# A change to a kernel

A Trainium2 kernel in Tile for eight cores. Each change is traced through the code before it is run; then its result is given, and at the end why.

## The inputs

From the reference program:

~~~python
D_MODEL = 1024
BATCH = 1
SEQ = 1024
DEPTH = 1
CHUNK = 64
GMLP_BLOCK = 128
GMLP_WIDTH = D_MODEL
GMLP_GROUPS = 8
GMLP_GROUP_DIM = GMLP_WIDTH // GMLP_GROUPS
CONV_WIDTH = D_MODEL
CONV_K = 3
PEER_HEADS = 8
PEER_KEY_DIM = 256
PEER_HALF = PEER_KEY_DIM // 2
PEER_N_KEYS = 128
PEER_N_EXPERTS = PEER_N_KEYS * PEER_N_KEYS
PEER_TOPK = 16
PEER_TOKEN_BLOCK = 128
IN_COLS = 2 * GMLP_WIDTH + 3 * CONV_WIDTH + 2 * D_MODEL
DEEPNORM_ALPHA = (2.0 * DEPTH) ** 0.25
DEEPNORM_BETA = (8.0 * DEPTH) ** -0.25
LN_EPS = 1e-5
kernel_name = "hybrid_gmlp_shortconv_peer_deepnorm_adaln"
_drawn_inputs = setup_float32
def setup_float32(seed: int = 0) -> dict:
    key = jax.random.key(0)
    ks = jax.random.split(key, 24)
    nrm = lambda k, shape, s: jax.random.normal(k, shape, jnp.float32) * s
    L, D = DEPTH, D_MODEL
    gate_bias = jnp.concatenate([jnp.zeros((2 * D,)), jnp.ones((D,))] * 2)
    return {
        "x": nrm(ks[0], (BATCH, SEQ, D), 1.0),
        "c": nrm(ks[1], (BATCH, D), 1.0),
        "w_cond": nrm(ks[2], (L, D, 6 * D), 0.5 * D ** -0.5),
        "b_cond": gate_bias[None] + nrm(ks[3], (L, 6 * D), 0.02),
        "w_in": nrm(ks[4], (L, D, IN_COLS), D ** -0.5),
        "gmlp_ln_g": 1.0 + nrm(ks[5], (L, GMLP_WIDTH), 0.05),
        "gmlp_ln_b": nrm(ks[6], (L, GMLP_WIDTH), 0.02),
        "w_spatial": nrm(ks[7], (L, GMLP_GROUPS, GMLP_BLOCK, GMLP_BLOCK), GMLP_BLOCK ** -0.5),
        "b_spatial": 1.0 + nrm(ks[8], (L, GMLP_GROUPS, GMLP_BLOCK), 0.1),
        "conv_w": nrm(ks[9], (L, CONV_K, CONV_WIDTH), CONV_K ** -0.5),
        "p_a": nrm(ks[10], (L, GMLP_WIDTH, D), DEEPNORM_BETA * GMLP_WIDTH ** -0.5),
        "p_b": nrm(ks[11], (L, CONV_WIDTH, D), DEEPNORM_BETA * CONV_WIDTH ** -0.5),
        "w_o": nrm(ks[12], (L, D, D), DEEPNORM_BETA * D ** -0.5),
        "ln1_g": 1.0 + nrm(ks[13], (L, D), 0.05),
        "ln1_b": nrm(ks[14], (L, D), 0.02),
        "w_q_peer": nrm(ks[15], (L, D, PEER_HEADS * PEER_KEY_DIM), D ** -0.5),
        "sub_keys": nrm(ks[16], (L, PEER_HEADS, 2, PEER_N_KEYS, PEER_HALF), PEER_HALF ** -0.5),
        "expert_u": nrm(ks[17], (L, PEER_N_EXPERTS, D), D ** -0.5),
        "expert_v": nrm(ks[18], (L, PEER_N_EXPERTS, D), DEEPNORM_BETA),
        "ln2_g": 1.0 + nrm(ks[19], (L, D), 0.05),
        "ln2_b": nrm(ks[20], (L, D), 0.02),
    }
def setup_float32(seed=0):
    import zlib
    import numpy as np
    out = dict(_drawn_inputs(seed))
    spreads = {}
    factors = {'gmlp_ln_b': 4.299, 'ln2_b': 2.951}
    for name, (base, spread) in spreads.items():
        noise = np.random.default_rng([zlib.crc32(name.encode()), seed]).standard_normal(out[name].shape)
        drawn = base * np.exp(spread * noise) if base else spread * noise
        out[name] = __import__('jax').numpy.asarray(drawn.astype(out[name].dtype))
    for name, factor in factors.items():
        out[name] = (out[name] * factor).astype(out[name].dtype)
    return out
def setup_inputs():
    return {k: jnp.asarray(v).astype(jnp.bfloat16) for k, v in setup_float32(0).items()}
~~~

## The kernel

This version passes the check below.

~~~python
import math
from concourse import mybir
import concourse.bass as bass
bf = mybir.dt.bfloat16
f32 = mybir.dt.float32
u32 = mybir.dt.uint32
i32 = mybir.dt.int32
ALU = mybir.AluOpType
AF = mybir.ActivationFunctionType
AX = mybir.AxisListType
RG = [list(range(8))]
CORES = ("core_a", "core_b", "hbm")
ALPHA = 2.0 ** 0.25
EPS = 1e-5
KB = 1024
def input_shard_spec():
    return {
        "x": (None, CORES, None),
        "w_cond": (None, None, CORES),
        "b_cond": (None, CORES),
        "gmlp_ln_g": (None, CORES),
        "gmlp_ln_b": (None, CORES),
        "w_spatial": (None, CORES, None, None),
        "b_spatial": (None, CORES, None),
        "conv_w": (None, None, CORES),
        "w_q_peer": (None, None, CORES),
        "sub_keys": (None, CORES, None, None, None),
        "expert_u": (None, CORES, None),
        "expert_v": (None, CORES, None),
    }
def kernel(tc, ins, outs):
    nc = tc.nc
    out = outs[0]
    V, S, G, T = nc.vector, nc.scalar, nc.gpsimd, nc.tensor
    pid = nc.sync.partition_id()
    with (
        tc.sbuf_pool(name="big", bufs=1) as big,
        tc.sbuf_pool(name="small", bufs=1) as sm,
        tc.psum_pool(name="ps", bufs=1) as ps,
    ):
        def B(name, shape, dt, off):
            return big.tile(shape, dt, name=name, offset=int(off))
        def mm_tile(name="mm"):
            return ps.tile([128, 512], f32, name=name, tag="mm", bufs=4)
        def aux_tile(shape, dt, name="aux"):
            return ps.tile(shape, dt, name=name, tag="aux", bufs=2)
        def dma(o, i):
            return tc.keep_in_program_order(nc.sync.dma_start(out=o, in_=i))
        pin = tc.keep_in_program_order
        class Pinned:
            def __getattr__(self, name):
                return lambda *a, **k: pin(getattr(V, name)(*a, **k))
        PV = Pinned()
        def gate(dst, src):
            tc.keep_in_program_order(G.tensor_copy(dst, src))
        x_own = sm.tile([128, 1024], bf, name="x_own")
        dma(x_own[:], ins["x"][0])
        rows_c = sm.tile([8, 128], bf, name="rows_c")
        dma(rows_c[:], ins["c"][0].rearrange("(k p) -> k p", p=128))
        rows = sm.tile([11, 128], bf, name="rows")
        w_cond = B("w_cond", [128, 8, 768], bf, 174 * KB)
        wc_src = ins["w_cond"][0].rearrange("(k p) c -> p k c", p=128)
        dma(w_cond[:, 0:4, :], wc_src[:, 0:4, :])
        dma(rows[0:6, :], ins["b_cond"][0].rearrange("(k p) -> k p", p=128))
        dma(rows[6:9, :], ins["conv_w"][0])
        dma(rows[9:10, :], ins["gmlp_ln_g"][:])
        dma(rows[10:11, :], ins["gmlp_ln_b"][:])
        dma(w_cond[:, 4:7, :], wc_src[:, 4:7, :])
        dma(w_cond[:, 7:8, :], wc_src[:, 7:8, :])
        w_in = {}
        def load_w(n, sec):
            w_in[n] = B("w_" + n, [128, 8, 128], bf, 160 * KB + 2 * KB * sec)
            return w_in[n], ins["w_in"][0, :, bass.ds(pid * 128 + sec * 1024, 128)].rearrange("(k p) c -> p k c", p=128)
        t_, src_ = load_w("u", 0)
        dma(t_[:], src_)
        wsp = sm.tile([128, 128], bf, name="wsp")
        bs_b = sm.tile([128, 128], bf, name="bs_b")
        pa = B("pa", [128, 8, 1024], bf, 64 * KB)
        pb = B("pb", [128, 8, 1024], bf, 80 * KB)
        wo = B("wo", [128, 8, 1024], bf, 128 * KB)
        iota_p = sm.tile([128, 1], i32, name="iota_p")
        G.iota(iota_p[:], pattern=[[0, 1]], base=0, channel_multiplier=1)
        iota_f = sm.tile([128, 128], bf, name="iota_f")
        G.iota(iota_f[:], pattern=[[1, 128]], base=0, channel_multiplier=0,
               allow_small_or_imprecise_dtypes=True)
        ip_f = sm.tile([128, 1], f32, name="ip_f")
        V.tensor_copy(ip_f[:], iota_p[:])
        ident = sm.tile([128, 128], bf, name="ident")
        V.tensor_scalar(ident[:], iota_f[:], ip_f[:], None, ALU.is_equal)
        neghalf = sm.tile([128, 8], f32, name="neghalf")
        V.memset(neghalf[:], -0.5)
        warm = sm.tile([128, 1], f32, name="warm")
        S.activation(warm[:], neghalf[:, 0:1], AF.Gelu_apprx_tanh)
        def rsqrt(o, var, n, name):
            ve = sm.tile([128, n], f32, name=name + "_ve")
            V.tensor_scalar(ve[:], var, EPS, None, ALU.add)
            G.tensor_tensor(o, ve[:], neghalf[:, 0:n], ALU.pow)
        def ln_aggr(st, name):
            mv = sm.tile([128, 2], f32, name=name + "_mv")
            V.bn_aggr(mv[:], st[:])
            rstd = sm.tile([128, 1], f32, name=name + "_rs")
            rsqrt(rstd[:], mv[:, 1:2], 1, name)
            return mv, rstd
        cTp = aux_tile([128, 8], bf)
        pin(T.transpose(cTp[:], rows_c[:], ident[0:8, 0:8]))
        cT = sm.tile([128, 8], f32, name="cT")
        PV.tensor_copy(cT[:], cTp[:])
        th = sm.tile([128, 8], f32, name="th")
        pin(S.activation(th[:], cT[:], AF.Tanh, scale=0.5))
        sc_f = sm.tile([128, 8], f32, name="sc_f")
        sc_b = sm.tile([128, 8, 2], bf, name="sc_b")
        st0 = sm.tile([128, 2, 6], f32, name="st0")
        for h in range(2):
            PV.bn_stats(st0[:, h, :], x_own[:, h * 512:(h + 1) * 512])
        mv0 = sm.tile([128, 2], f32, name="ln0_mv")
        PV.bn_aggr(mv0[:], st0[:])
        rs0 = sm.tile([128, 1], f32, name="ln0_rs")
        ve0 = sm.tile([128, 1], f32, name="ln0_ve")
        PV.tensor_scalar(ve0[:], mv0[:, 1:2], EPS, None, ALU.add)
        G.tensor_tensor(rs0[:], ve0[:], neghalf[:, 0:1], ALU.pow)
        PV.scalar_tensor_tensor(sc_f[:], th[:], 1.0, cT[:], ALU.add, ALU.mult)
        PV.tensor_copy(sc_b[:, :, 0], sc_f[:])
        PV.tensor_tensor(sc_b[:, :, 1], sc_f[:], sc_b[:, :, 0], ALU.subtract)
        xn = B("xn", [128, 1024], bf, 0)
        PV.tensor_scalar(xn[:], x_own[:], mv0[:, 0:1], rs0[:], ALU.subtract, ALU.mult)
        lnT = sm.tile([128, 8, 128], bf, name="lnT")
        tp = aux_tile([128, 8, 128], bf)
        smallT = sm.tile([128, 11], f32, name="smallT")
        modp = aux_tile([128, 6, 3, 2], f32)
        def mod_part(k0, k1):
            for j in range(6):
                for k in range(k0, k1):
                    pin(T.matmul(modp[:, j, (k0 + 3) // 4, :], lhsT=w_cond[:, k, j * 128:(j + 1) * 128],
                                 rhs=sc_b[:, k, :], start=(k == k0), stop=(k == k1 - 1)))
        mod_part(0, 4)
        for k in range(8):
            pin(T.transpose(tp[:, k, :], xn[:, k * 128:(k + 1) * 128], ident[:]))
        smp = ps.tile([128, 11], bf, name="smp", tag="mm", bufs=4)
        pin(T.transpose(smp[:], rows[:], ident[0:11, 0:11]))
        PV.tensor_copy(lnT[:, 0:4, :], tp[:, 0:4, :])
        PV.tensor_copy(smallT[:], smp[:])
        pin(S.copy(lnT[:, 4:8, :], tp[:, 4:8, :]))
        LNP = [(0, 1), (1, 2), (2, 4), (4, 6), (6, 8)]
        lnh = [B(f"lnT_all{m}", [128, 8, k1 - k0, 128], bf, (128 + 2 * k0) * KB) for m, (k0, k1) in enumerate(LNP)]
        for k0, k1 in ((4, 7), (7, 8)):
            mod_part(k0, k1)
        warm_p = mm_tile("warm_p")
        for _ in range(5):
            pin(T.matmul(warm_p[:], lhsT=ident[:], rhs=xn[:, 0:512], start=True, stop=True))
        mod_s = sm.tile([128, 6], f32, name="mod_s")
        PV.tensor_reduce(mod_s[:], modp[:].rearrange("p j a b -> p j (a b)"), AX.X, ALU.add)
        mod_loc = sm.tile([128, 6], f32, name="mod_loc")
        PV.scalar_tensor_tensor(mod_loc[:], mod_s[:], 0.5, smallT[:, 0:6], ALU.mult, ALU.add)
        mod_all = sm.tile([128, 48], f32, name="mod_all")
        with tc.collective(replica_groups=RG, shared_outs=[t[:] for t in lnh] + [mod_all[:]], sems=6) as cc:
            def gather_ln(m):
                k0, k1 = LNP[m]
                return cc.remote_dma_broadcast_einops(
                    lnh[m][:].rearrange("p r k t -> p r (k t)"),
                    lnT[:, k0:k1, :].rearrange("p k t -> p (k t)"),
                    remote_sem=cc.sems[m], repeat="R p f -> S p R f")
            incs = [gather_ln(0)]
            wc_, wcs_ = load_w("c", 3)
            gate(wc_[0:1, 0, 0:1], lnT[0:1, 0, 0:1])
            dma(wc_[:, 0:4, :], wcs_[:, 0:4, :])
            i1 = cc.remote_dma_broadcast_einops(mod_all[:].rearrange("p (r f) -> p r f", r=8), mod_loc[:],
                                                remote_sem=cc.sems[5], repeat="R p f -> S p R f")
            incs.append(gather_ln(1))
            for m in range(2, 5):
                incs.append(gather_ln(m))
            gate(wc_[0:1, 4, 0:1], mod_loc[0:1, 0:1])
            dma(wc_[:, 4:8, :], wcs_[:, 4:8, :])
            t_, src_ = load_w("v", 1)
            gate(t_[0:1, 0, 0:1], mod_loc[0:1, 0:1])
            dma(t_[:], src_)
            cc.wait_inc(cc.sems[0], incs[0], acquire=[lnh[0][:]])
            cc.wait_inc(cc.sems[5], i1, acquire=[mod_all[:]])
            for m in range(1, 5):
                cc.wait_inc(cc.sems[m], incs[m], acquire=[lnh[m][:]])
        dma(wsp[:], ins["w_spatial"][0, 0])
        dma(bs_b[:], ins["b_spatial"][0].to_broadcast([128, 128]))
        for n, sec in (("z", 4), ("b", 2), ("ga", 5), ("gb", 6)):
            t_, src_ = load_w(n, sec)
            dma(t_[:], src_)
        un = [B(f"un{i}", [128, 1024], bf, 96 * KB + 2 * KB * i) for i in range(16)]
        usrc = ins["expert_u"][0].rearrange("(i p) d -> i p d", p=128)
        pa_src = ins["p_a"][0].rearrange("(k p) c -> p k c", p=128)
        pb_src = ins["p_b"][0].rearrange("(k p) c -> p k c", p=128)
        wo_src = ins["w_o"][0].rearrange("(k p) c -> p k c", p=128)
        dma(pa[:, 0:4, :], pa_src[:, 0:4, :])
        scp = sm.tile([128, 2, 8], f32, name="scp")
        PV.tensor_scalar(scp[:, 0, :], mod_all[:, 8:16], 1.0, None, ALU.add)
        hT = B("hT", [128, 8, 1024], bf, 144 * KB)
        for m, (k0, k1) in enumerate(LNP):
            for k in range(k0, k1):
                PV.tensor_scalar(hT[:, k, :].rearrange("p (r t) -> p r t", r=8), lnh[m][:, :, k - k0, :],
                                 scp[:, 0, k:k + 1], mod_all[:, k:k + 1], ALU.mult, ALU.add)
        PV.tensor_scalar(scp[:, 1, :], mod_all[:, 32:40], 1.0, None, ALU.add)
        identf = sm.tile([128, 128], f32, name="identf")
        G.tensor_copy(identf[:], ident[:])
        ones_f = sm.tile([128, 128], f32, name="ones_f")
        G.memset(ones_f[:], 1.0)
        ones_b = sm.tile([128, 128], bf, name="ones_b")
        G.memset(ones_b[:], 1.0)
        g1f = sm.tile([128, 8], f32, name="g1f")
        V.tensor_scalar(g1f[:], mod_all[:, 16:24], 0.5, None, ALU.mult)
        gtp = aux_tile([8, 128], f32)
        g1T = B("g1T", [8, 128], f32, 21 * KB)
        g1r = B("g1r", [128, 1024], f32, 178 * KB)
        g1d = nc.dram_tensor("g1d", [8, 128], f32)
        u_g = B("u_g", [128, 1024], bf, 6 * KB)
        pu_ = [mm_tile(), mm_tile()]
        pc_ = [mm_tile(), mm_tile()]
        for n, p_, ks in (("u", pu_, range(4)), ("c", pc_, range(4)), ("u", pu_, range(4, 8)), ("c", pc_, range(4, 8))):
            for k in ks:
                for h in range(2):
                    pin(T.matmul(p_[h][:], lhsT=w_in[n][:, k, :], rhs=hT[:, k, h * 512:(h + 1) * 512],
                                 start=(k == 0), stop=(k == 7)))
        T.transpose(gtp[:], g1f[:], identf[:])
        S.copy(g1T[:], gtp[:])
        for h in range(2):
            S.activation(u_g[:, h * 512:(h + 1) * 512], pu_[h][:], AF.Gelu_apprx_tanh)
        v_g = B("v_g", [128, 8, 128], f32, 0)
        vst = sm.tile([128, 8, 6], f32, name="vst")
        for h in range(2):
            pv = mm_tile()
            for b4 in range(4):
                tb = 4 * h + b4
                for k in range(8):
                    v_last = T.matmul(pv[:, b4 * 128:(b4 + 1) * 128], lhsT=hT[:, k, tb * 128:(tb + 1) * 128],
                             rhs=w_in["v"][:, k, :], start=(k == 0), stop=(k == 7))
            S.activation(v_g[:, 4 * h:4 * h + 4, :].rearrange("p b c -> p (b c)"), pv[:], AF.Gelu_apprx_tanh)
            for b4 in range(4):
                V.bn_stats(vst[:, 4 * h + b4, :], v_g[:, 4 * h + b4, :])
        vst_all = B("vst_all", [128, 8, 48], f32, 21.5 * KB)
        with tc.collective(replica_groups=RG, shared_outs=[vst_all[:]], sems=1) as cc:
            inc = cc.remote_dma_broadcast_einops(vst_all[:], vst[:].rearrange("p b s -> p (b s)"),
                                                 remote_sem=cc.sems[0], repeat="R p f -> S p R f")
            gate(pa[0:1, 4, 0:1], vst[0:1, 0, 0:1])
            dma(pa[:, 4:8, :], pa_src[:, 4:8, :])
            dma(g1d[:, :], g1T[:])
            for g_ in range(2):
                dma(pb[:, 4 * g_:4 * g_ + 4, :], pb_src[:, 4 * g_:4 * g_ + 4, :])
            cc.wait_inc(cc.sems[0], inc, acquire=[vst_all[:]])
        last_mm = [v_last]
        def projT(n):
            res = []
            for h in range(2):
                p_ = mm_tile()
                for k in range(8):
                    last_mm[0] = T.matmul(p_[:], lhsT=w_in[n][:, k, :], rhs=hT[:, k, h * 512:(h + 1) * 512],
                                          start=(k == 0), stop=(k == 7))
                res.append(p_)
            return res
        def a2a(src, dst):
            with tc.collective(replica_groups=RG, shared_outs=[dst], sems=1) as cc:
                inc = cc.remote_dma_broadcast_einops(dst, src, remote_sem=cc.sems[0],
                                                     rearrange="R p S f -> S p R f")
                cc.wait_inc(cc.sems[0], inc, acquire=[dst])
        def rx(n, off):
            return B("rx_" + n, [128, 8, 128], bf, off)
        v3 = lambda t: t[:].rearrange("p (s f) -> p s f", s=8)
        ya_r, yb_r, ta_r, tb_r = rx("ya", 24 * KB), rx("yb", 26 * KB), rx("ta", 28 * KB), rx("tb", 30 * KB)
        zc = B("zc", [128, 1026], f32, 14 * KB)
        PV.memset(zc[:, 0:2], 0.0)
        wtp = aux_tile([128, 128], bf)
        pin(T.transpose(wtp[:], wsp[:], ident[:]))
        wT = sm.tile([128, 128], bf, name="wT")
        PV.tensor_copy(wT[:], wtp[:])
        PV.memset(wT[64:128, 0:64], 0.0)
        c_s = [B(f"c_s{h}", [128, 512], f32, (10 + 2 * h) * KB) for h in range(2)]
        for h, p_ in enumerate(pc_):
            S.copy(c_s[h][:], p_[:])
        rsp = aux_tile([128, 128], f32)
        with tc.issue_after(last_mm[0].ins):
            T.matmul(rsp[:], lhsT=ones_b[:], rhs=wT[:], start=True, stop=True)
        vmv = sm.tile([128, 8, 2], f32, name="vmv")
        va = vst_all[:].rearrange("p r (b s) -> p r b s", b=8)
        vcp = B("vcp", [128, 8, 48], f32, 18.25 * KB)
        PV.tensor_copy(vcp[:].rearrange("p b (r s) -> p b r s", r=8), va.rearrange("p r b s -> p b r s"))
        for tb in range(8):
            PV.bn_aggr(vmv[:, tb, :], vcp[:, tb, :])
        vrs = sm.tile([128, 8], f32, name="vrs")
        ve_ = sm.tile([128, 8], f32, name="vln_ve")
        PV.tensor_scalar(ve_[:], vmv[:, :, 1], EPS, None, ALU.add)
        G.tensor_tensor(vrs[:], ve_[:], neghalf[:], ALU.pow)
        tci = B("tci", [128, 128], f32, 23.25 * KB)
        PV.scalar_tensor_tensor(tci[:], rsp[:], smallT[:, 10:11], bs_b[:], ALU.mult, ALU.add)
        pz = projT("z")
        def conv_in(h):
            PV.tensor_tensor(zc[:, 2 + h * 512:2 + (h + 1) * 512], pz[h][:], c_s[h][:], ALU.mult)
        y1 = {}
        def conv_tap(h, i):
            z_ = zc[:, h * 512 + i:h * 512 + 512 + i]
            if i == 0:
                y1[h] = B(f"y1{h}", [128, 512], f32, (10 + 2 * h) * KB)
                PV.tensor_scalar(y1[h][:], z_, smallT[:, 6:7], None, ALU.mult)
            else:
                PV.scalar_tensor_tensor(y1[h][:], z_, smallT[:, 6 + i:7 + i], y1[h][:], ALU.mult, ALU.add)
        conv_in(0)
        conv_tap(0, 0)
        conv_tap(0, 1)
        v_n = B("v_n", [128, 8, 128], bf, 4 * KB)
        for tb in range(8):
            PV.tensor_scalar(v_n[:, tb, :], v_g[:, tb, :], vmv[:, tb, 0:1], vrs[:, tb:tb + 1],
                             ALU.subtract, ALU.mult)
        conv_in(1)
        pb_ = projT("b")
        y_a = B("y_a", [128, 1024], bf, 8 * KB)
        for h in range(2):
            pm_ = aux_tile([128, 512], f32)
            with tc.issue_after(last_mm[0].ins):
                for b4 in range(4):
                    T.matmul(pm_[:, b4 * 128:(b4 + 1) * 128], lhsT=v_n[:, 4 * h + b4, :], rhs=wT[:],
                             start=True, stop=True)
            mx = B(f"mx{h}", [128, 4, 128], f32, 2 * KB * h)
            PV.scalar_tensor_tensor(mx[:], pm_[:].rearrange("p (b i) -> p b i", b=4), smallT[:, 9:10],
                                    tci[:].unsqueeze(1).to_broadcast([128, 4, 128]), ALU.mult, ALU.add)
            PV.tensor_tensor(y_a[:, h * 512:(h + 1) * 512], mx[:].rearrange("p b i -> p (b i)"),
                             u_g[:, h * 512:(h + 1) * 512], ALU.mult)
        for h, i in ((0, 2), (1, 0), (1, 1), (1, 2)):
            conv_tap(h, i)
        y_b = B("y_b", [128, 1024], bf, 19 * KB)
        for h, p_ in enumerate(pb_):
            PV.tensor_tensor(y_b[:, h * 512:(h + 1) * 512], p_[:], y1[h][:], ALU.mult)
        ta = B("ta", [128, 1024], bf, 4 * KB)
        tb_ = B("tb_", [128, 1024], bf, 6 * KB)
        for n, t_ in (("ga", ta), ("gb", tb_)):
            for h, p_ in enumerate(projT(n)):
                S.activation(t_[:, h * 512:(h + 1) * 512], p_[:], AF.Tanh, scale=0.5)
        recv4 = [ya_r, ta_r, yb_r, tb_r]
        with tc.collective(replica_groups=RG, shared_outs=[r_[:] for r_ in recv4], sems=4) as cc:
            incs = []
            for m, t_ in enumerate((y_a, ta, y_b, tb_)):
                incs.append(cc.remote_dma_broadcast_einops(recv4[m][:], v3(t_), remote_sem=cc.sems[m],
                                                           rearrange="R p S f -> S p R f"))
                if m in (0, 3):
                    q = m // 3
                    gate(wo[0:1, 0, 512 * q:512 * q + 1], t_[0:1, 0:1])
                    for n in (2 * q, 2 * q + 1):
                        dma(wo[:, :, 256 * n:256 * n + 256], wo_src[:, :, 256 * n:256 * n + 256])
            for m in range(4):
                cc.wait_inc(cc.sems[m], incs[m], acquire=[recv4[m][:]])
        dma(g1r[:], g1d[:, :].rearrange("(o k) p -> o (k p)", o=1).to_broadcast([128, 1024]))
        ln1g = B("ln1g", [128, 1024], bf, 182 * KB)
        ln1b = B("ln1b", [128, 1024], bf, 184 * KB)
        dma(ln1g[:], ins["ln1_g"][:].to_broadcast([128, 1024]))
        dma(ln1b[:], ins["ln1_b"][:].to_broadcast([128, 1024]))
        for i in range(8):
            dma(un[i][:], usrc[i])
        for i in range(8, 11):
            dma(un[i][:], usrc[i])
        wq = B("wq", [128, 8, 256], bf, 160 * KB)
        dma(wq[:], ins["w_q_peer"][0].rearrange("(k p) c -> p k c", p=128))
        skn = sm.tile([128, 2, 128], bf, name="skn")
        dma(skn[:], ins["sub_keys"][0, 0].rearrange("p k d -> k p d"))
        rowl = sm.tile([8, 2, 128], bf, name="rowl")
        dma(rowl[:, 0, :], ins["ln2_g"][0].rearrange("(c f) -> c f", f=128))
        dma(rowl[:, 1, :], ins["ln2_b"][0].rearrange("(c f) -> c f", f=128))
        for i in range(11, 14):
            dma(un[i][:], usrc[i])
        mgT = B("mgT", [128, 8, 128], bf, 14 * KB)
        pA = [mm_tile() for _ in range(2)]
        pB = [mm_tile() for _ in range(2)]
        pB2 = mm_tile()
        for h in range(2):
            for w_, src, dst in ((pa, ya_r, pA), (pb, yb_r, pB)):
                for d in range(4 * h, 4 * h + 4):
                    for k in range(8):
                        o_ = pB2 if w_ is pb and d > 5 else dst[h]
                        m_last = T.matmul(o_[:, (d % 4) * 128:(d % 4 + 1) * 128], lhsT=w_[:, k, d * 128:(d + 1) * 128],
                                 rhs=src[:, k, :], start=(k == 0), stop=(k == 7))
            m1 = B(f"m1{h}", [128, 512], f32, 0 if h == 0 else 4 * KB)
            m2 = B(f"m2{h}", [128, 512], f32, (2 if h == 0 else 6) * KB)
            fl = lambda t, b0, b1: t[:, b0:b1, :].rearrange("p b t -> p (b t)")
            PV.scalar_tensor_tensor(m1[:], fl(ta_r, 4 * h, 4 * h + 4), 1.0, pA[h][:], ALU.add, ALU.mult)
            for b0, b1 in ((0, 4),) if h == 0 else ((0, 2), (2, 4)):
                cs = slice(128 * b0, 128 * b1)
                PV.scalar_tensor_tensor(m2[:, cs], fl(tb_r, 4 * h + b0, 4 * h + b1), 1.0, (pB2 if h and b0 else pB[h])[:, cs], ALU.add, ALU.mult)
                PV.tensor_tensor(fl(mgT, 4 * h + b0, 4 * h + b1), m1[:, cs], m2[:, cs], ALU.add)
        x1p = B("x1p", [128, 1024], f32, 152 * KB)
        with tc.issue_after(last_mm[0].ins):
            S.activation(x1p[:], x_own[:], AF.Copy, scale=ALPHA)
        x1 = B("x1", [128, 1024], f32, 174 * KB)
        st1 = sm.tile([128, 4, 6], f32, name="st1")
        st2 = sm.tile([128, 2, 6], f32, name="st2")
        HALF = [slice(0, 512), slice(512, 1024)]
        QUART = [slice(256 * n, 256 * n + 256) for n in range(4)]
        po = [mm_tile()[:, 0:256] for _ in range(4)]
        for n, ks in ((0, range(4)), (1, range(4)), (0, (4, 5)), (1, (4, 5)), (0, (6, 7)), (1, (6, 7)), (2, range(8)), (3, range(8))):
            for k in ks:
                po_last = pin(T.matmul(po[n], lhsT=mgT[:, k, :], rhs=wo[:, k, QUART[n]], start=(k == 0), stop=(k == 7)))
        t1 = [B(f"t1{n}", [128, 256], f32, (10 + n) * KB) for n in range(4)]
        for step in "t0 x0 t1 x1 t2 x2 b1 b0 t3 x3 b2 b3".split():
            n = int(step[1])
            sl = QUART[n]
            if step[0] == "t":
                PV.tensor_tensor(t1[n][:], po[n], g1r[:, sl], ALU.mult)
            elif step[0] == "x":
                pin((V if n % 2 else G).tensor_tensor(x1p[:, sl], x1p[:, sl], t1[n][:], ALU.add))
            else:
                PV.bn_stats(st1[:, n, :], x1p[:, sl])
        ut = [B(f"ut{i}", [128, 8, 128], bf, 64 * KB + 2 * KB * i) for i in range(16)]
        def u_transpose(i, after, evac=S.copy):
            up = ps.tile([128, 8, 128], bf, name="up", tag=("aux", "g")[i % 2], bufs=2)
            with tc.issue_after(after.ins):
                for k in range(8):
                    T.transpose(up[:, k, :], un[i][:, k * 128:(k + 1) * 128], ident[:])
            if evac:
                evac(ut[i][:], up[:])
            return up
        for i in range(8):
            u_transpose(i, po_last)
        up8 = u_transpose(8, po_last, None)
        for i in range(9, 11):
            u_transpose(i, po_last)
        mv1, rs1 = ln_aggr(st1, "ln1")
        for n, sl in enumerate(HALF):
            V.scalar_tensor_tensor(x1[:, sl], x1p[:, sl], mv1[:, 0:1], ln1g[:, sl], ALU.subtract, ALU.mult)
        for n, sl in enumerate(HALF):
            V.scalar_tensor_tensor(x1[:, sl], x1[:, sl], rs1[:], ln1b[:, sl], ALU.mult, ALU.add)
            V.bn_stats(st2[:, n, :], x1[:, sl])
        mv2, rs2 = ln_aggr(st2, "ln2")
        h2n = B("h2n", [128, 1024], f32, 156 * KB)
        h2T = sm.tile([128, 8, 128], bf, name="lnT")
        PIECES = [(0, 1), (1, 2), (2, 4), (4, 6), (6, 8)]
        h2h = [B(f"h2a{m}", [128, 8, k1 - k0, 128], bf, (128 + 2 * k0) * KB) for m, (k0, k1) in enumerate(PIECES)]
        PV.tensor_copy(ut[8][:], up8[:])
        h2_last = [None]
        h2_ps = {}
        def h2norm(k0, k1):
            cs = slice(128 * k0, 128 * k1)
            PV.tensor_scalar(h2n[:, cs], x1[:, cs], mv2[:, 0:1], rs2[:], ALU.subtract, ALU.mult)
            t_ = mm_tile()
            for k in range(k0, k1):
                h2_ps[k] = t_[:, (k - k0) * 128:(k - k0 + 1) * 128]
                h2_last[0] = pin(T.transpose(h2_ps[k], h2n[:, k * 128:(k + 1) * 128], identf[:]))
        def h2mod(k0, k1):
            for k in range(k0, k1):
                PV.tensor_scalar(h2T[:, k, :], h2_ps[k], scp[:, 1, k:k + 1],
                                 mod_all[:, 24 + k:25 + k], ALU.mult, ALU.add)
        h2norm(0, 1)
        h2norm(1, 3)
        u_transpose(11, h2_last[0])
        h2mod(0, 1)
        h2norm(3, 5)
        u_transpose(12, h2_last[0])
        h2mod(1, 3)
        h2norm(5, 8)
        u_transpose(13, h2_last[0])
        h2mod(3, 8)
        with tc.collective(replica_groups=RG, shared_outs=[t_[:] for t_ in h2h], sems=5) as cc:
            incs = [cc.remote_dma_broadcast_einops(
                h2h[m][:].rearrange("p r k t -> p r (k t)"),
                h2T[:, k0:k1, :].rearrange("p k t -> p (k t)"),
                remote_sem=cc.sems[m], repeat="R p f -> S p R f") for m, (k0, k1) in enumerate(PIECES)]
            for m in range(5):
                cc.wait_inc(cc.sems[m], incs[m], acquire=[h2h[m][:]])
        def h2a(h, k):
            m = max(m for m in range(5) if PIECES[m][0] <= k)
            return h2h[m][:, 4 * h:4 * h + 4, k - PIECES[m][0], :]
        gate(un[14][0:1, 0:1], h2h[4][0:1, 0, 0, 0:1])
        for i in range(14, 16):
            dma(un[i][:], usrc[i])
        vt = B("vt", [128, 16, 1024], bf, 32 * KB)
        vsrc = ins["expert_v"][0].rearrange("(i p) d -> p i d", p=128)
        for i in range(4):
            if i == 0:
                gate(vt[0:1, 0, 0:1], h2h[4][0:1, 0, 0, 0:1])
            dma(vt[:, 4 * i:4 * i + 4, :], vsrc[:, 4 * i:4 * i + 4, :])
        skT = sm.tile([128, 2, 128], bf, name="skT")
        skp = aux_tile([128, 2, 128], bf)
        for i in range(2):
            T.transpose(skp[:, i, :], skn[:, i, :], ident[:])
        S.copy(skT[:], skp[:])
        qh = B("qh", [128, 2, 1024], bf, 144 * KB)
        ql = B("ql", [128, 2, 1024], bf, 148 * KB)
        s_sb = B("s_sb", [128, 16, 128], f32, 0)
        pq = [[mm_tile() for p in range(2)] for h in range(2)]
        q3 = [(0, 0), (0, 1), (1, 0)]
        order = [(hp, 0) for hp in q3] + [(hp, 1) for hp in q3] + [((1, 1), 0), ((1, 1), 1)]
        for k0, k1 in PIECES[2:]:
            order += [((h, p), k) for h in range(2) for p in range(2) for k in range(k0, k1)]
        for (h, p), k in order:
            q_last = T.matmul(pq[h][p][:], lhsT=wq[:, k, p * 128:(p + 1) * 128], rhs=h2a(h, k),
                              start=(k == 0), stop=(k == 7))
        for h in range(2):
            for p in range(2):
                S.copy(qh[:, p, HALF[h]], pq[h][p][:])
                V.tensor_tensor(ql[:, p, HALF[h]], pq[h][p][:], qh[:, p, HALF[h]], ALU.subtract)
            for g in range(2 * h, 2 * h + 2):
                pss = mm_tile()
                for i in range(4):
                    R, p = 2 * g + i // 2, i % 2
                    o_ = pss[:, i * 128:(i + 1) * 128]
                    T.matmul(o_, lhsT=qh[:, p, R * 128:(R + 1) * 128], rhs=skT[:, p, :], start=True, stop=False)
                    T.matmul(o_, lhsT=ql[:, p, R * 128:(R + 1) * 128], rhs=skT[:, p, :], start=False, stop=True)
                S.copy(s_sb[:, 4 * g:4 * g + 4, :].rearrange("p b t -> p (b t)"), pss[:])
        for i in range(14, 16):
            u_transpose(i, q_last)
        iota_a = B("iota_a", [128, 8, 16, 16], bf, 152 * KB)
        pin(G.iota(iota_a[:], pattern=[[0, 8], [1, 16], [0, 16]], base=0, channel_multiplier=0,
                   allow_small_or_imprecise_dtypes=True))
        iota_e = B("iota_e", [128, 128, 8], bf, 172 * KB)
        pin(G.iota(iota_e[:], pattern=[[1, 128], [0, 8]], base=0, channel_multiplier=0,
                   allow_small_or_imprecise_dtypes=True))
        NEG = -3.0e38
        tv = sm.tile([128, 16, 16], f32, name="tv")
        ti = sm.tile([128, 16, 16], u32, name="ti")
        s2 = sm.tile([128, 128], f32, name="s2", bufs=2)
        def top16(vals, idx, src, tmp):
            V.max(out=vals[:, 0:8], in_=src)
            V.max_index(out=idx[:, 0:8], in_max=vals[:, 0:8], in_values=src)
            V.match_replace(out=tmp, in_to_replace=vals[:, 0:8], in_values=src, imm_value=NEG)
            V.max(out=vals[:, 8:16], in_=tmp)
            V.max_index(out=idx[:, 8:16], in_max=vals[:, 8:16], in_values=tmp)
        for hp in range(16):
            s2 = sm.tile([128, 128], f32, name="s2", bufs=2)
            top16(tv[:, hp, :], ti[:, hp, :], s_sb[:, hp, :], s2[:])
        tif = sm.tile([128, 16, 16], bf, name="tif")
        V.tensor_copy(tif[:], ti[:])
        tis = tif[:].rearrange("p (h s) a -> p h s a", s=2)
        tir = []
        for s in range(2):
            tr_ = B(f"tir{s}", [128, 8, 16, 16], bf, (144 + 4 * s) * KB)
            S.copy(tr_[:], tis[:, :, s, :].unsqueeze(3).to_broadcast([128, 8, 16, 16]))
            tir.append(tr_)
        tv4 = tv[:].rearrange("p (h s) k -> p h s k", s=2)
        cand = B("cand", [128, 8, 112], f32, 8 * KB)
        for h in range(8):
            V.tensor_tensor(cand[:, h, 0:64].rearrange("p (a b) -> p a b", a=4),
                            tv4[:, h, 0, 0:4].unsqueeze(2).to_broadcast([128, 4, 16]),
                            tv4[:, h, 1, :].unsqueeze(1).to_broadcast([128, 4, 16]), ALU.add)
            V.tensor_tensor(cand[:, h, 64:112].rearrange("p (a b) -> p a b", a=12),
                            tv4[:, h, 0, 4:16].unsqueeze(2).to_broadcast([128, 12, 4]),
                            tv4[:, h, 1, 0:4].unsqueeze(1).to_broadcast([128, 12, 4]), ALU.add)
        cv = sm.tile([128, 8, 16], f32, name="cv")
        cpos = sm.tile([128, 8, 16], u32, name="cpos")
        for h in range(8):
            s2 = sm.tile([128, 128], f32, name="s2", bufs=2)
            top16(cv[:, h, :], cpos[:, h, :], cand[:, h, :], s2[:, 0:112])
        ex = B("ex", [128, 8, 16], f32, 11.5 * KB)
        V.tensor_tensor(ex[:], cv[:], cv[:, :, 0:1].to_broadcast([128, 8, 16]), ALU.subtract)
        S.activation(ex[:], ex[:], AF.Exp)
        es = sm.tile([128, 8], f32, name="es")
        V.tensor_reduce(es[:], ex[:], AX.X, ALU.add)
        er = sm.tile([128, 8], f32, name="er")
        V.reciprocal(er[:], es[:])
        lists = sm.tile([128, 3, 128], bf, name="lists")
        V.tensor_tensor(lists[:, 2, :].rearrange("p (h k) -> p h k", h=8), ex[:],
                        er[:].unsqueeze(2).to_broadcast([128, 8, 16]), ALU.mult)
        pi = cpos[:].rearrange("p h k -> p (h k)")
        scr = iter(range(6))
        def SC(name, dt):
            return B(name, [128, 128], dt, 16 * KB + 512 * next(scr))
        def ib(name, a, s1, o1, s2_=None, o2=None):
            t = SC(name, u32)
            if o2 is None:
                V.tensor_scalar(t[:], a, s1, None, o1)
            else:
                V.tensor_scalar(t[:], a, s1, s2_, o1, o2)
            return t
        a1 = ib("a1", pi, 4, ALU.logical_shift_right)
        a2 = ib("a2", pi, 2, ALU.logical_shift_right)
        b1 = ib("b1", pi, 15, ALU.bitwise_and)
        b2 = ib("b2", pi, 3, ALU.bitwise_and)
        mk = SC("mk", f32)
        V.tensor_scalar(mk[:], pi, 64.0, None, ALU.is_ge)
        df = SC("df", f32)
        ab = sm.tile([128, 2, 128], bf, name="ab")
        V.scalar_tensor_tensor(df[:], a2[:], -12.0, a1[:], ALU.add, ALU.subtract)
        V.tensor_tensor(df[:], df[:], mk[:], ALU.mult)
        V.tensor_tensor(ab[:, 0, :], df[:], a1[:], ALU.add)
        df2 = B("df2", [128, 128], f32, 19 * KB)
        V.tensor_tensor(df2[:], b2[:], b1[:], ALU.subtract)
        V.tensor_tensor(df2[:], df2[:], mk[:], ALU.mult)
        V.tensor_tensor(ab[:, 1, :], df2[:], b1[:], ALU.add)
        for s in range(2):
            eq = B(f"eq{s}", [128, 8, 16, 16], bf, (21 + 4 * s) * KB)
            V.tensor_tensor(eq[:], iota_a[:], ab[:, s, :].rearrange("p (h k) -> p h k", h=8).unsqueeze(2)
                            .to_broadcast([128, 8, 16, 16]), ALU.is_equal)
            V.tensor_tensor(eq[:], eq[:], tir[s][:], ALU.mult)
            for w_ in (8, 4, 2):
                V.tensor_tensor(eq[:, :, 0:w_, :], eq[:, :, 0:w_, :], eq[:, :, w_:2 * w_, :], ALU.add)
            V.tensor_tensor(lists[:, s, :].rearrange("p (h k) -> p h k", h=8), eq[:, :, 0, :], eq[:, :, 1, :], ALU.add)
        ltp = aux_tile([128, 3, 128], bf)
        for s in range(3):
            T.transpose(ltp[:, s, :], lists[:, s, :], ident[:])
        lT_loc = sm.tile([128, 3, 128], bf, name="lT_loc")
        V.tensor_copy(lT_loc[:], ltp[:])
        lT = sm.tile([128, 3, 128], bf, name="lT")
        with tc.collective(replica_groups=RG, shared_outs=[lT[:]], sems=1) as cc:
            inc = cc.remote_dma_broadcast_einops(
                lT[:].rearrange("p s t -> p (s t)"), lT_loc[:].rearrange("p s t -> p (s t)"),
                remote_sem=cc.sems[0], rearrange="R (S q) f -> S (R q) f")
            cc.wait_inc(cc.sems[0], inc, acquire=[lT[:]])
        gs_t = {}
        def g_block(q, b8):
            if b8 == 0:
                gs_t[q] = B(f"gs{q % 2}", [128, 8, 16, 32], bf, (144 + 8 * (q % 2)) * KB)
            gs = gs_t[q]
            W = PV if q == 3 and b8 > 0 else V
            oh = B(f"oh{b8 % 2}", [128, 2, 128, 8], bf, (164 + 4 * (b8 % 2)) * KB)
            t0 = 32 * q + 8 * b8
            br = lambda s_: lT[:, s_, t0:t0 + 8].unsqueeze(1).to_broadcast([128, 128, 8])
            W.tensor_tensor(oh[:, 0, :, :], iota_e[:], br(1), ALU.is_equal)
            W.tensor_tensor(oh[:, 1, :, :], iota_e[:], br(0), ALU.is_equal)
            W.tensor_tensor(oh[:, 1, :, :], oh[:, 1, :, :], br(2), ALU.mult)
            for b4 in range(2):
                gp = ps.tile([128, 4, 128], f32, name="g", tag="g", bufs=2)
                for t in range(4):
                    m_ = T.matmul(gp[:, t, :], lhsT=oh[:, 0, :, 4 * b4 + t], rhs=oh[:, 1, :, 4 * b4 + t],
                                  start=True, stop=True)
                    if q == 3 and b8 > 0:
                        pin(m_)
                tt = 8 * b8 + 4 * b4
                S.copy(gs[:].rearrange("p s i t -> p (s i) t")[:, :, tt:tt + 4], gp[:].rearrange("p t e -> p e t"))
        def g_exchange(q):
            gr = B(f"gr{q}", [128, 8, 16, 32], bf, 8 * q * KB)
            a2a(gs_t[q][:].rearrange("p s i t -> p s (i t)"), gr[:].rearrange("p r i t -> p r (i t)"))
            return gr
        g_recv = []
        for q in range(3):
            for b8 in range(4):
                g_block(q, b8)
            g_recv.append(g_exchange(q))
        g_block(3, 0)
        def gated(j, i0=0, i1=16, part=None):
            gr = g_recv[j // 2]
            wj = part or B(f"wj{j % 2}", [128, 16, 8, 16], bf, (178 + 4 * (j % 2)) * KB)
            PV.tensor_tensor(wj[:, i0:i1], act[:, i0:i1, :, 16 * j:16 * j + 16],
                             gr[:, :, i0:i1, 16 * (j % 2):16 * (j % 2) + 16].rearrange("p r i t -> p i r t"), ALU.mult)
            return wj
        act = B("act", [128, 16, 8, 128], bf, 96 * KB)
        for i in range(16):
            pu = [mm_tile(), mm_tile()]
            for h in range(2):
                for k in range(8):
                    T.matmul(pu[h][:], lhsT=ut[i][:, k, :], rhs=h2a(h, k),
                             start=(k == 0), stop=(k == 7))
                S.activation(act[:, i, 4 * h:4 * h + 4, :].rearrange("p r t -> p (r t)"), pu[h][:],
                             AF.Gelu_apprx_tanh)
            if i == 13:
                wj0 = gated(0, 0, 12)
        gated(0, 12, 16, wj0)
        x1c = B("x1c", [128, 8, 128], f32, 64 * KB)
        for j in range(8):
            dma(x1c[:, j, :], x1[16 * j:16 * j + 16, :].rearrange("t (c f) -> t c f", c=8))
        mve = sm.tile([128, 8, 3], f32, name="mve")
        pm_i = sm.tile([128, 1], i32, name="pm_i")
        pin(V.tensor_scalar(pm_i[:], iota_p[:], 15, 3, ALU.bitwise_and, ALU.logical_shift_left))
        pm = sm.tile([128, 8], f32, name="pm")
        sel = B("sel", [128, 8, 128], bf, 82 * KB)
        for c in range(8):
            V.tensor_scalar(pm[:, c:c + 1], pm_i[:], float(c), None, ALU.add)
            V.tensor_scalar(sel[:, c, :], iota_f[:], pm[:, c:c + 1], None, ALU.is_equal)
        iota_t = B("iota_t", [128, 16, 8], i32, 84.5 * KB)
        pin(G.iota(iota_t[:], pattern=[[1, 16], [0, 8]], base=0, channel_multiplier=0))
        iota_tf = B("iota_tf", [128, 128], f32, 89 * KB)
        V.tensor_copy(iota_tf[:], iota_t[:].rearrange("p t c -> p (t c)"))
        pt_i = sm.tile([128, 1], i32, name="pt_i")
        V.tensor_scalar(pt_i[:], iota_p[:], 3, None, ALU.logical_shift_right)
        pt_f = sm.tile([128, 1], f32, name="pt_f")
        V.tensor_copy(pt_f[:], pt_i[:])
        blk = B("blk", [128, 128], f32, 85 * KB)
        V.tensor_scalar(blk[:], iota_tf[:], pt_f[:], 0.125, ALU.is_equal, ALU.mult)
        g2x = B("g2x", [128, 16, 8], f32, 84 * KB)
        V.tensor_copy(g2x[:], mod_all[:, 40:48].unsqueeze(1).to_broadcast([128, 16, 8]))
        blk7 = B("blk7", [128, 128], f32, 87 * KB)
        V.tensor_scalar(blk7[:], iota_tf[:], pt_f[:], 1.0 / 1024, ALU.is_equal, ALU.mult)
        eps3 = sm.tile([128, 3], f32, name="eps3")
        V.memset(eps3[:], 0.0)
        V.memset(eps3[:, 2:3], 128 * EPS)
        V.memset(mve[:, 7, :], 0.0)
        iota_c = sm.tile([8, 128], bf, name="iota_c")
        G.iota(iota_c[:], pattern=[[0, 16], [1, 8]], base=0, channel_multiplier=0, allow_small_or_imprecise_dtypes=True)
        e8 = sm.tile([8, 128], bf, name="e8")
        V.tensor_scalar(e8[:], iota_c[:], ip_f[0:8, :], None, ALU.is_equal)
        ov = [out[0].rearrange("(r j p2) (c f) -> j (p2 c) r f", r=8, j=8, c=c) for c in (8, 4)]
        y = B("y", [128, 8, 128], f32, 90 * KB)
        last = [None, None]
        def values(wj, pf, i0, i1, cols=HALF):
            for i in range(i0, i1):
                for p_, cs in zip(pf, cols):
                    pin(T.matmul(p_[:, 0:cs.stop - cs.start], lhsT=wj[:, i, :, :].rearrange("p r t -> p (r t)"),
                                 rhs=vt[:, i, cs], start=(i == 0), stop=(i == 15)))
        def exchange(j, pf):
            part = B(f"part{j % 2}", [128, 1024], bf, (68 + 2 * (j % 2)) * KB)
            rc = B(f"rc{j % 2}", [128, 8, 128], bf, (72 + 2 * (j % 2)) * KB)
            S.copy(part[:, 0:512], pf[0][:])
            PV.tensor_copy(part[:, 512:1024], pf[1][:])
            with tc.collective(replica_groups=RG, shared_outs=[rc[:]], sems=1) as cc:
                inc = cc.remote_dma_broadcast_einops(rc[:], part[:].rearrange("p (c f) -> p c f", c=8),
                                                     remote_sem=cc.sems[0], rearrange="R (S t) c f -> S (t c) R f")
                cc.wait_inc(cc.sems[0], inc, acquire=[rc[:]])
            return rc
        def exchange_cols(cc, sem, p_, part, rc, cs):
            S.copy(part[:, cs], p_[:, 0:cs.stop - cs.start])
            r_ = rc[:, cs.start // 128:cs.stop // 128, :]
            return cc.remote_dma_broadcast_einops(r_.rearrange("p c f -> p (c f)"), part[:, cs],
                                                  remote_sem=sem, rearrange="R (S t) f -> S (R t) f")
        pr_t = []
        def collect(rc, c0, c1):
            if c0 == 0:
                pr_t.append(aux_tile([128, 128], f32))
            for c in range(c0, c1):
                pin(T.matmul(pr_t[0][:], lhsT=sel[:, c, :], rhs=rc[:, c, :], start=(c == 0), stop=(c == 7)))
            return pr_t[0]
        def residual(j, rc):
            if j < 7:
                acc = B(f"acc{j % 2}", [128, 4, 128], f32, (94 + 0.5 * 0) * KB)
                PV.tensor_tensor(acc[:], rc[:, 0:4, :], rc[:, 4:8, :], ALU.add)
                PV.tensor_tensor(acc[:, 0:2, :], acc[:, 0:2, :], acc[:, 2:4, :], ALU.add)
                PV.tensor_tensor(y[:, j, :], acc[:, 0, :], acc[:, 1, :], ALU.add)
                PV.tensor_tensor(y[:, j, :], y[:, j, :], g2c[:], ALU.mult)
            else:
                pr = collect(rc, 0, 8)
                PV.tensor_tensor(y[:, j, :], pr[:], g2c[:], ALU.mult)
                PV.scalar_tensor_tensor(y[:, j, :], x1c[:, j, :], ALPHA, y[:, j, :], ALU.mult, ALU.add,
                                        accum_out=mve[:, j, 0:1])
                ysq = B("ysq", [128, 128], f32, 94 * KB)
                PV.scalar_tensor_tensor(ysq[:], y[:, j, :], 1.0, y[:, j, :], ALU.mult, ALU.mult,
                                        accum_out=mve[:, j, 2:3])
                return
            PV.scalar_tensor_tensor(y[:, j, :], x1c[:, j, :], ALPHA, y[:, j, :], ALU.mult, ALU.add)
            st = sm.tile([128, 6], f32, name="stf", bufs=2)
            PV.bn_stats(st[:], y[:, j, :])
            PV.bn_aggr(mve[:, j, 0:2], st[:])
            PV.scalar_tensor_tensor(mve[:, j, 2:3], mve[:, j, 0:1], mve[:, j, 0:1], mve[:, j, 1:2], ALU.mult, ALU.add)
        def normalise(j0, j1, b, fa_pre=None):
            n = j1 - j0
            rs = sm.tile([128, n], f32, name=f"rsf{b}")
            vr = sm.tile([128, n], f32, name=f"vr{b}")
            if b < 7:
                mp = aux_tile([128, n, 3], f32)
                pin(T.matmul(mp[:].rearrange("p j s -> p (j s)"), lhsT=blk[:],
                             rhs=mve[:, j0:j1, :].rearrange("p j s -> p (j s)"), start=True, stop=True))
                ms = sm.tile([128, n, 3], f32, name=f"ms{b}")
                PV.tensor_copy(ms[:], mp[:])
                PV.tensor_tensor(vr[:], ms[:, :, 0], ms[:, :, 0], ALU.mult)
                PV.scalar_tensor_tensor(vr[:], ms[:, :, 2], EPS, vr[:], ALU.add, ALU.subtract)
            else:
                ms = mp7
                m7 = mp7[:].rearrange("p j s -> p (j s)")
                for c in (0, 2):
                    pin(T.matmul(m7[:, c:c + 1], lhsT=blk7[:], rhs=mve[:, 7, c:c + 1], start=False, stop=(c == 2)))
                nm = sm.tile([128, 1], f32, name="nm7")
                PV.tensor_scalar(nm[:], m7[:, 0:1], m7[:, 0:1], -1.0, ALU.mult, ALU.mult)
                PV.tensor_tensor(vr[:], m7[:, 2:3], nm[:], ALU.add)
            pin(G.tensor_tensor(rs[:], vr[:], neghalf[:, 0:n], ALU.pow))
            fin = B(f"fin{b}", [128, n, 128], bf, 76 * KB + 256 * b)
            W = 2 if n == 1 else 1
            fa = fa_pre or B(f"fa{b}", [128 // W, 8, n, 128 * W], bf, (160 if b == 0 else 144 + 4 * b) * KB)
            for j in range(j0, j1):
                PV.scalar_tensor_tensor(y[:, j, :], y[:, j, :], ms[:, j - j0, 0:1], ln2c[:, 0, :],
                                       ALU.subtract, ALU.mult)
            for j in range(j0, j1):
                PV.scalar_tensor_tensor(fin[:, j - j0, :], y[:, j, :], rs[:, j - j0:j - j0 + 1], ln2c[:, 1, :],
                                       ALU.mult, ALU.add)
            return fin, fa, W
        def gather_out(cc, sem, fin, fa, W):
            return cc.remote_dma_broadcast_einops(fa[:].rearrange("p r j f -> p r (j f)"),
                                                  fin[:].rearrange("p j f -> p (j f)"), remote_sem=sem,
                                                  repeat="R (p b) f -> S p R (b f)", sizes={"b": W})
        def last_norm(j0, j1, b):
            fin, fa, W = normalise(j0, j1, b)
            if b < 7:
                with tc.collective(replica_groups=RG, shared_outs=[fa[:]], sems=1) as cc:
                    inc = gather_out(cc, cc.sems[0], fin, fa, W)
                    cc.wait_inc(cc.sems[0], inc, acquire=[fa[:]])
                for j in range(j0, j1):
                    dma(ov[W - 1][j], fa[:, :, j - j0, :])
                return
            halves = [fa[0:32], fa[32:64]]
            with tc.collective(replica_groups=RG, shared_outs=halves, sems=2) as cc:
                incs = [cc.remote_dma_broadcast_einops(halves[m].rearrange("p r j f -> p r (j f)"),
                                                       fin[64 * m:64 * m + 64].rearrange("p j f -> p (j f)"),
                                                       remote_sem=cc.sems[m], repeat="R (p b) f -> S p R (b f)",
                                                       sizes={"b": W}) for m in range(2)]
                for m in range(2):
                    cc.wait_inc(cc.sems[m], incs[m], acquire=[halves[m]])
            for m in range(2):
                dma(ov[W - 1][j0][32 * m:32 * m + 32], halves[m][:, :, 0, :])
        wj = wj0
        rc = None
        for j in range(8):
            cur, rc0 = wj, rc
            pf = [mm_tile(), mm_tile()]
            if j == 7:
                part = B("part1", [128, 1024], bf, 70 * KB)
                rc = B("rc1", [128, 8, 128], bf, 74 * KB)
                values(cur, pf, 0, 2, HALF[:1])
                last_norm(5, 6, 5)
                values(cur, pf, 2, 10, HALF[:1])
                residual(6, rc0)
                values(cur, pf, 10, 16, HALF[:1])
                fa6 = B("fa6", [64, 8, 1, 256], bf, 168 * KB)
                rcs = [rc[:, 0:4, :], rc[:, 4:6, :], rc[:, 6:8, :]]
                with tc.collective(replica_groups=RG, shared_outs=rcs + [fa6[:]], sems=4) as cc:
                    incs = [exchange_cols(cc, cc.sems[0], pf[0], part, rc, HALF[0])]
                    values(cur, pf[1:], 0, 14, QUART[2:3])
                    norm6 = normalise(6, 7, 6, fa6)
                    mp7 = aux_tile([128, 1, 3], f32)
                    pin(T.matmul(mp7[:].rearrange("p j s -> p (j s)"), lhsT=blk7[:], rhs=eps3[:],
                                 start=True, stop=False))
                    values(cur, pf[1:], 14, 16, QUART[2:3])
                    incs.append(exchange_cols(cc, cc.sems[1], pf[1], part, rc, QUART[2]))
                    inc6 = gather_out(cc, cc.sems[3], *norm6)
                    p_ = mm_tile()
                    values(cur, (p_,), 0, 16, QUART[3:4])
                    incs.append(exchange_cols(cc, cc.sems[2], p_, part, rc, QUART[3]))
                    cc.wait_inc(cc.sems[0], incs[0], acquire=[rcs[0]])
                    for m in (1, 2):
                        cc.wait_inc(cc.sems[m], incs[m], acquire=[rcs[m]])
                    cc.wait_inc(cc.sems[3], inc6, acquire=[fa6[:]])
                gate(fa6[0:1, 0, 0, 0:1], fa6[0:1, 0, 0, 0:1])
                dma(ov[1][6], fa6[:, :, 0, :])
                break
            values(cur, pf, 0, 4)
            if j == 4:
                last_norm(0, 3, 0)
            elif j > 4:
                last_norm(j - 2, j - 1, j - 2)
            values(cur, pf, 4, 6)
            if j < 3:
                g_block(3, j + 1)
            wj = gated(j + 1)
            if j == 0:
                lnp = aux_tile([128, 2, 128], f32)
                for s in range(2):
                    pin(T.matmul(lnp[:, s, :], lhsT=e8[:], rhs=rowl[:, s, :], start=True, stop=True))
                ln2c = B("ln2c", [128, 2, 128], f32, 85.5 * KB)
                PV.tensor_copy(ln2c[:], lnp[:])
                g2p = aux_tile([128, 128], f32)
                pin(T.matmul(g2p[:], lhsT=g2x[:].rearrange("p t c -> p (t c)"), rhs=identf[:], start=True, stop=True))
                g2c = B("g2c", [128, 128], f32, 86.5 * KB)
                PV.tensor_copy(g2c[:], g2p[:])
            values(cur, pf, 6, 9)
            if j > 0:
                residual(j - 1, rc0)
            values(cur, pf, 9, 16)
            rc = exchange(j, pf)
            if j == 2:
                g_recv.append(g_exchange(3))
        residual(7, rc)
        last_norm(7, 8, 7)
~~~

## The check

Each version is built for the chip and then run in the instruction-level simulator with its race detector on. The run must end, and the outputs must be finite and agree with the reference within bounds. A version can fail by a data race, a semaphore race, a deadlock, NaN or inf, wrong values, a read of memory that it has not written, or a refusal by the build. The simulator fills memory that was never written with NaN and refuses most reads of bytes that still belong to an earlier tile. Tile gives a tile its slot at its first write; tiles of one tag take their slots in the order in which the code first writes them, while other ready work may be reordered; a deadlock over slots is found when the kernel is built.

## Change 1, to the kernel above

~~~diff
--- before.py
+++ after.py
@@ -48,9 +48,11 @@
             return tc.keep_in_program_order(nc.sync.dma_start(out=o, in_=i))
         pin = tc.keep_in_program_order
         class Pinned:
+            def __init__(self, engine):
+                self.engine = engine
             def __getattr__(self, name):
-                return lambda *a, **k: pin(getattr(V, name)(*a, **k))
-        PV = Pinned()
+                return lambda *a, **k: pin(getattr(self.engine, name)(*a, **k))
+        PV = Pinned(V)
         def gate(dst, src):
             tc.keep_in_program_order(G.tensor_copy(dst, src))
         x_own = sm.tile([128, 1024], bf, name="x_own")
@@ -415,11 +417,13 @@
         for i in range(9, 11):
             u_transpose(i, po_last)
         mv1, rs1 = ln_aggr(st1, "ln1")
+        SHARE = [(PV, HALF[0]), (PV, QUART[2]), (Pinned(G), QUART[3])]
+        for e, sl in SHARE:
+            e.scalar_tensor_tensor(x1[:, sl], x1p[:, sl], mv1[:, 0:1], ln1g[:, sl], ALU.subtract, ALU.mult)
+        for e, sl in SHARE:
+            e.scalar_tensor_tensor(x1[:, sl], x1[:, sl], rs1[:], ln1b[:, sl], ALU.mult, ALU.add)
         for n, sl in enumerate(HALF):
-            V.scalar_tensor_tensor(x1[:, sl], x1p[:, sl], mv1[:, 0:1], ln1g[:, sl], ALU.subtract, ALU.mult)
-        for n, sl in enumerate(HALF):
-            V.scalar_tensor_tensor(x1[:, sl], x1[:, sl], rs1[:], ln1b[:, sl], ALU.mult, ALU.add)
-            V.bn_stats(st2[:, n, :], x1[:, sl])
+            PV.bn_stats(st2[:, n, :], x1[:, sl])
         mv2, rs2 = ln_aggr(st2, "ln2")
         h2n = B("h2n", [128, 1024], f32, 156 * KB)
         h2T = sm.tile([128, 8, 128], bf, name="lnT")
@@ -444,11 +448,12 @@
         u_transpose(11, h2_last[0])
         h2mod(0, 1)
         h2norm(3, 5)
-        u_transpose(12, h2_last[0])
+        up12 = u_transpose(12, h2_last[0], None)
         h2mod(1, 3)
         h2norm(5, 8)
         u_transpose(13, h2_last[0])
         h2mod(3, 8)
+        PV.tensor_copy(ut[12][:], up12[:])
         with tc.collective(replica_groups=RG, shared_outs=[t_[:] for t_ in h2h], sems=5) as cc:
             incs = [cc.remote_dma_broadcast_einops(
                 h2h[m][:].rearrange("p r k t -> p r (k t)"),
~~~

### Trace

1. The hunks in order.
   - Hunk 1: `Pinned` takes an engine; `PV = Pinned(V)`. No buffer is touched.
   - Hunk 2: the four x1 updates become six, over `SHARE`. The last 256 columns go to GpSimd, all are pinned, and the two `bn_stats` follow them. It touches x1, x1p, ln1g, ln1b, mv1, rs1, st2.
   - Hunk 3: `u_transpose(12, h2_last[0], None)` skips the ScalarE evacuation and keeps `up12` (tag aux, bufs=2).
   - Hunk 4: `PV.tensor_copy(ut[12][:], up12[:])` after `h2mod(3, 8)`.

2. Does the wrapper still dispatch every old call? `__getattr__` runs only for names not found normally. `self.engine` is set in `__init__`, so reading it does not recurse. `PV.bn_stats` resolves to `pin(getattr(V, "bn_stats")(...))`, as before. `Pinned(G)` gives the pinned GpSimd form, with `G` bound at the top by `V, S, G, T = ...`. The later `W = PV if q == 3 and b8 > 0 else V` only uses the instance. Hunk 1 changes no instruction.

3. Do the shares cover x1 exactly? `HALF[0]` is 0:512, `QUART[2]` is 512:768, `QUART[3]` is 768:1024. Both lists are defined before `SHARE`. The sum is 512+256+256 = 1024 with no overlap.
   - First trip: VectorE, 0:512, x1 = (x1p − mean) · ln1g.
   - Middle trip: VectorE, 512:768.
   - Last trip: GpSimd, 768:1024.
   The second loop applies `rs1` and `ln1b` to the same slices, so the formula is unchanged in every column.

4. Who writes the operands first? x1p 768:1024 is written by step x3, `(V if n % 2 else G)` with n=3, hence VectorE. GpSimd now reads it, a cross-engine read. mv1 comes from `V.bn_aggr`, rs1 from `G.tensor_tensor(... ALU.pow)` on GpSimd. ln1g and ln1b come from the sync-queue `dma` calls. Are these ordered? All are tiles written by traced instructions, and Tile generates the semaphores from its access history. The GpSimd statement also depends on mv1, which reads `st1` after all four `bn_stats`, including b3, which reads x3's output.

5. GpSimd to GpSimd through SBUF: the first statement writes x1 768:1024 and the second reads it in place. The Trainium skill warns that consecutive Pool instructions are not a barrier between the Q7 cores. Here every operand lies on partition p for output p, so core k reads only its own 16 partitions. rs1, also made on GpSimd, is [128, 1] on those same partitions. The cross-core hazard does not arise, and Tile tracks the read after write besides.

6. Is `scalar_tensor_tensor` legal on GpSimd? Its operands are SBUF: x1p fp32, ln1g bf16, a [128, 1] fp32 scalar, x1 fp32. None is in PSUM, which GpSimd could not touch. All start at partition 0; byte offsets are 768·4 and 768·2, element-aligned. Subtract, mult and add are ordinary fp32 operations. The other GpSimd calls in the kernel are copy, memset, iota and `tensor_tensor`. The Trainium skill does not say that this three-operand form is refused on GpSimd, and does not list it as accepted either. This point stays partly open.

7. The st2 readers: `PV.bn_stats(st2[:, 1, :], x1[:, 512:1024])` reads 512:768 from VectorE and 768:1024 from GpSimd. Could VectorE read ahead of GpSimd's second write? Both touch the tile x1, so a wait on the GpSimd instruction is generated. `h2norm` reads x1 only after mv2, which needs st2. The x1c DMA comes much later. For n=0 the read is 0:512, VectorE's own output, tracked too. Both `bn_stats` fill st2[:, 0:2, :] before `ln_aggr(st2, "ln2")`.

8. Can the new pins close a cycle? The pinned VectorE order is now: the t/x steps, two x1 updates, two more, two `bn_stats`, `ut[8]` copy, h2norm work. On GpSimd the two statements sit after x0 and x2. The first GpSimd statement needs only mv1; the second needs rs1, an unpinned GpSimd instruction that needs only `ve` from VectorE. Neither needs a later pinned instruction. The `ut[8]` copy is held behind the x1 chain, as it was before the change, and up8 keeps its aux slot until then; that chain uses no aux tile. up10 takes the slot up6 frees through ScalarE. No cycle appears.

9. The aux slots around up12, by hand. Even i use aux: up8 in one slot, up10 in the other. up12 is first written after `h2norm(3, 5)` and needs up8's or up10's release. up8 is released by `PV.tensor_copy(ut[8][:], up8[:])`, earlier in the pinned order; up10 by its ScalarE copy. The next aux user is `skp`, which can use whichever of the two slots is free. Does the copy of up12 wait on anything behind it? It waits for eight transposes, which wait on `un[12]` (an earlier DMA) and h2_last from `h2norm(3, 5)`. All precede it. up13 uses tag g and is evacuated by ScalarE.

10. mm slots: `h2norm` opens four mm tiles with k ranges (0,1), (1,3), (3,5), (5,8). The po tiles are released by the t0 to t3 steps, before any x1 work. No change here.

11. Does ut[12] hold the right data before its use? `ut` is B at 64 KB + 24 KB = 88 KB, 2 KB, inside old pb (80 to 96 KB). Its first write is now the VectorE copy, and Tile orders it behind pb's matmul readers. Shapes are [128, 8, 128] bf16 on both sides. The PSUM read is one bank, 2048 bytes, and the SBUF write is bf16, so the narrow PSUM-write rule is not involved. The reader is `lhsT=ut[i][:, k, :]` at i=12, much later. PE writing up12 and VectorE reading it share a bank, but the reader waits for the eight transposes.

12. Does the copy disturb the h2T collective? It sits on VectorE after the last `h2mod`, whose outputs feed the sends. ut12 is not part of the collective. No semaphore is added or removed by hand.

13. Weighing: coverage, ordering, slots and values all close. The riskiest new access is the read by `bn_stats` of x1 768:1024 written by GpSimd, closed by Tile's dependency on the tile x1. What remains is whether the build takes `scalar_tensor_tensor` on GpSimd; if it does not, the failure would be a refusal (H). Nothing shown forbids it, so the forecast is a pass.

Verdict before the run: it passes the check (chance of passing: 69 in 100).

### Result

The version was refused by the build.

~~~text
ValueError: I-971: Engine Pool is invalid for TensorScalarPtr instruction. Must be DVE. A scalar_tensor_tensor runs only on the Vector engine (DVE), and the compiler refuses the program. Use nc.vector.scalar_tensor_tensor
~~~

## Trying a fix

Error I-971 refuses engine Pool for a TensorScalarPtr instruction and says that `scalar_tensor_tensor` runs only on the Vector engine. The third entry of `SHARE`, `(Pinned(G), QUART[3])`, makes both `e.scalar_tensor_tensor` loops issue that form on GpSimd for columns 768:1024, once with `mv1[:, 0:1]` and once with `rs1[:]`. Steps 6 and 13 left this open; the build decides it before anything runs. The wrapper and the `up12` hunks are not involved, and no other printed line calls this form on GpSimd. To keep the last quarter on GpSimd, a repair has to put it in a form that GpSimd takes. Each fused update splits into two `tensor_tensor` calls, the form of step x2, with the [128, 1] scalar broadcast to 256 columns. This avoids pointer scalars, which `tensor_scalar` would keep.

~~~diff
--- before.py
+++ after.py
@@ -418,9 +418,15 @@
             u_transpose(i, po_last)
         mv1, rs1 = ln_aggr(st1, "ln1")
-        SHARE = [(PV, HALF[0]), (PV, QUART[2]), (Pinned(G), QUART[3])]
-        for e, sl in SHARE:
-            e.scalar_tensor_tensor(x1[:, sl], x1p[:, sl], mv1[:, 0:1], ln1g[:, sl], ALU.subtract, ALU.mult)
-        for e, sl in SHARE:
-            e.scalar_tensor_tensor(x1[:, sl], x1[:, sl], rs1[:], ln1b[:, sl], ALU.mult, ALU.add)
+        SHARE = [HALF[0], QUART[2]]
+        PG = Pinned(G)
+        x1q = x1[:, QUART[3]]
+        for sl in SHARE:
+            PV.scalar_tensor_tensor(x1[:, sl], x1p[:, sl], mv1[:, 0:1], ln1g[:, sl], ALU.subtract, ALU.mult)
+        PG.tensor_tensor(x1q, x1p[:, QUART[3]], mv1[:, 0:1].to_broadcast([128, 256]), ALU.subtract)
+        PG.tensor_tensor(x1q, x1q, ln1g[:, QUART[3]], ALU.mult)
+        for sl in SHARE:
+            PV.scalar_tensor_tensor(x1[:, sl], x1[:, sl], rs1[:], ln1b[:, sl], ALU.mult, ALU.add)
+        PG.tensor_tensor(x1q, x1q, rs1[:].to_broadcast([128, 256]), ALU.mult)
+        PG.tensor_tensor(x1q, x1q, ln1b[:, QUART[3]], ALU.add)
         for n, sl in enumerate(HALF):
             PV.bn_stats(st2[:, n, :], x1[:, sl])
~~~

No `scalar_tensor_tensor` is left on GpSimd, and the four replacements compute the same subtract, multiply, multiply and add in fp32. All operands are in SBUF and aligned by partition, and `x1` is still tracked up to `bn_stats`. No tile or byte is added. The new risks are the mixed fp32 and bf16 inputs and the zero-step broadcast on GpSimd, both ordinary operands, and a fault in the `up12` ordering that the refusal hid. A pass is likely. Chance of passing: 86 in 100.

The patched version passed the check.

The run confirms that the build takes all four `PG.tensor_tensor` calls, two with a bf16 input and two with a broadcast [128, 1] input, and that the check passes; the patched version was not run on a chip. The patch cures the fault for the check and keeps the last 256 columns on GpSimd. It gives up the fused form there: two instructions become four. The `up12` hunk passed only together with the rest.

## Why change 1 failed

The rule that decides the case comes from the build's message: an instruction form belongs to particular engines, and the fused three-operand form belongs to VectorE alone. Where its operands lie, how they are aligned and which ALU operations it names cannot change that. Slots, order and coverage play no part in the refusal.

Before the change the same updates were issued through `V`, on the engine that the rule requires; that alone protected these lines.

On a chip. The build refuses this version, so no program exists and nothing reaches a chip.

The trace in hindsight. Step 6 reached the right question, "Is `scalar_tensor_tensor` legal on GpSimd?", and answered it from operand placement, alignment and ALU operations. None of these decides which engine accepts `scalar_tensor_tensor`. It left the point "partly open", and step 13 turned it into a pass with "Nothing shown forbids it", which closes a step on the absence of a rule.

The printed kernel gave a hint, not a proof: every `scalar_tensor_tensor` there goes through `V` or `PV`, while compute on `G` is `tensor_copy`, `tensor_tensor`, `iota` and `memset`. A new pair of engine and instruction should have weighed more in the odds. Step 13 did name a refusal as the remaining failure. The patched version uses a form that the kernel already issues on `G`.

Step 8 is too narrow where it says that the first GpSimd statement "needs only mv1": it also reads `x1p` and `ln1g`, and the second also reads `ln1b` and the first one's `x1`. Its `rs1` likewise needs `neghalf` from VectorE besides `ve`. All are written earlier, so no cycle follows. Step 1 lists four hunks where the diff prints three; its hunks 3 and 4 are one. The coverage in step 3 and the slot count in step 9 hold.

To carry over. When a change moves an instruction to another engine, check that the engine accepts that instruction form, apart from its operands' memory and dtypes. By the message here, `scalar_tensor_tensor` belongs to VectorE only.
